# A change to a kernel

A Trainium2 kernel in raw Bass. Each change is traced through the code before it is run; then its result is given, and at the end why.

## The inputs

From the reference program:

~~~python
D_MODEL = 1024
BATCH = 1
SEQ = 256
DEPTH = 2
N_DENSE = (DEPTH + 1) // 2
N_MOE = DEPTH // 2
MLA_HEADS = 8
MLA_NOPE = 64
MLA_ROPE = 32
MLA_QK = MLA_NOPE + MLA_ROPE
MLA_V = 64
MLA_Q_RANK = D_MODEL // 4
MLA_KV_RANK = D_MODEL // 4
ROPE_BASE = 10000.0
Q_BLOCK = 128
GLA_HEADS = 4
GLA_DK = 64
GLA_DV = 128
GLA_GATE_RANK = 16
GLA_TAU = 16.0
GLA_CHUNK = 16
POOL_WINDOWS = (2, 4, 8, 16)
POOL_GROUP = 128
POOL_WIDTH = 4 * POOL_GROUP
N_BRANCH = 3
BRANCH_WIDTH = 512
D_FF = 2816
N_EXPERTS = 8
TOP_K = 2
D_EXPERT = 1408
EPS = 1e-6
IN_SPLITS = (MLA_Q_RANK, MLA_KV_RANK, MLA_ROPE,
             GLA_HEADS * GLA_DK, GLA_HEADS * GLA_DK, GLA_HEADS * GLA_DV, GLA_GATE_RANK, GLA_HEADS * GLA_DV,
             POOL_WIDTH, N_BRANCH * D_MODEL)
D_IN = sum(IN_SPLITS)
kernel_name = 'hybrid_mla_gla_pool_gated_moe'
_drawn_inputs = setup_inputs
def setup_inputs(seed: int = 0) -> dict:
    key = jax.random.key(seed)
    ks = jax.random.split(key, 32)
    f32 = jnp.float32
    def w(k, shape, fan_in):
        return jax.random.normal(k, shape, f32) * fan_in ** -0.5
    def gain(k, shape):
        return 1.0 + 0.05 * jax.random.normal(k, shape, f32)
    x = jax.random.normal(ks[0], (BATCH, SEQ, D_MODEL), f32)
    offset = jax.random.randint(ks[1], (BATCH, 1), 0, 1024, dtype=jnp.int32)
    positions = jnp.arange(SEQ, dtype=jnp.int32)[None, :] + offset
    return {
        'x': x,
        'positions': positions,
        'g_mix': gain(ks[2], (DEPTH, D_MODEL)),
        'w_in': w(ks[3], (DEPTH, D_MODEL, D_IN), D_MODEL),
        'g_cq': gain(ks[4], (DEPTH, MLA_Q_RANK)),
        'w_uq': w(ks[5], (DEPTH, MLA_Q_RANK, MLA_HEADS * MLA_QK), MLA_Q_RANK),
        'g_ckv': gain(ks[6], (DEPTH, MLA_KV_RANK)),
        'w_ukv': w(ks[7], (DEPTH, MLA_KV_RANK, MLA_HEADS * (MLA_NOPE + MLA_V)), MLA_KV_RANK),
        'g_qk_q': gain(ks[8], (DEPTH, MLA_QK)),
        'g_qk_k': gain(ks[9], (DEPTH, MLA_QK)),
        'w_gla_gate_up': w(ks[10], (DEPTH, GLA_GATE_RANK, GLA_HEADS * GLA_DK), GLA_GATE_RANK),
        'b_gla_gate': 0.1 * jax.random.normal(ks[11], (DEPTH, GLA_HEADS * GLA_DK), f32),
        'g_gla_out': gain(ks[12], (DEPTH, GLA_DV)),
        'w_pool': w(ks[13], (DEPTH, len(POOL_WINDOWS), POOL_GROUP, POOL_GROUP), POOL_GROUP),
        'pool_scale': gain(ks[14], (DEPTH, POOL_WIDTH)),
        'w_branch': w(ks[15], (DEPTH, N_BRANCH, BRANCH_WIDTH, D_MODEL), BRANCH_WIDTH),
        'w_out': w(ks[16], (DEPTH, D_MODEL, D_MODEL), D_MODEL),
        'g_ffn': gain(ks[17], (DEPTH, D_MODEL)),
        'w_ffn_gate': w(ks[18], (N_DENSE, D_MODEL, D_FF), D_MODEL),
        'w_ffn_up': w(ks[19], (N_DENSE, D_MODEL, D_FF), D_MODEL),
        'w_ffn_down': w(ks[20], (N_DENSE, D_FF, D_MODEL), D_FF),
        'w_router': w(ks[21], (N_MOE, D_MODEL, N_EXPERTS), D_MODEL),
        'w_exp_gate': w(ks[22], (N_MOE, N_EXPERTS, D_MODEL, D_EXPERT), D_MODEL),
        'w_exp_up': w(ks[23], (N_MOE, N_EXPERTS, D_MODEL, D_EXPERT), D_MODEL),
        'w_exp_down': w(ks[24], (N_MOE, N_EXPERTS, D_EXPERT, D_MODEL), D_EXPERT),
    }
def setup_inputs(seed=0):
    import zlib
    import numpy as np
    out = dict(_drawn_inputs(seed))
    spreads = {}
    factors = {'g_cq': 3.548, 'g_ckv': 2.795, 'g_qk_q': 4.46, 'g_qk_k': 4.525}
    for name, (base, spread) in spreads.items():
        noise = np.random.default_rng([zlib.crc32(name.encode()), seed]).standard_normal(out[name].shape)
        drawn = base * np.exp(spread * noise) if base else spread * noise
        out[name] = __import__('jax').numpy.asarray(drawn.astype(out[name].dtype))
    for name, factor in factors.items():
        out[name] = (out[name] * factor).astype(out[name].dtype)
    return out
~~~

## The kernel

This version passes the check below. Parts that the changes do not touch are left out, as marked.

~~~python
import concourse.bass as bass
from concourse import mybir
from contextlib import ExitStack
import numpy as np
D, T, DEPTH, P = 1024, 256, 2, 128
KD = D // P
TT = T // P
H, NOPE, ROPE, DV = 8, 64, 32, 64
QK = NOPE + ROPE
HALF = ROPE // 2
RANK = D // 4
KR = RANK // P
GH, GDK, GDV, GRANK, GC = 4, 64, 128, 16, 16
TAU = 16.0
LEVELS = 8
# ... lines 16 to 19 left out
DFF, NE, DE = 2816, 8, 1408
# ... lines 21 to 32 left out
UF = DE
FT = UF // P
GROUPS = [(0, 3), (3, 3), (6, 3), (9, 2)]
UNIT_LOADS = ["G0", "U0", "G1", "U1", "D0", "G2", "U2", "D1", "G3", "U3", "D2", "D3"]
NDENSE = DFF // UF
CAP, FEW = 96, 64
SMALL = (3, 6)
PASSES = -(-T // FEW)
HALVES = 2 * len(UNIT_LOADS)
NSPLIT, ESPLIT = 3, 4
# ... lines 43 to 45 left out
EGROUPS = [(0, 4), (4, 4), (8, 3)]
EDOWN = [(0, 3), (3, 3), (6, 2), (8, 3)]
EORDER = ["G0", "U0", "G1", "U1", "G2", "D0", "U2", "D1", "D2", "D3"]
EPIECES = []
for _name in EORDER:
    _g = int(_name[1])
    if _name[0] == "D":
        EPIECES += [(_name, _g, half, 0) for half in range(2)]
# ... lines 54 to 56 left out
assert len(EPIECES) == HALVES
U_LAST = {g: max(j for j, x in enumerate(EPIECES) if x[0] == f"U{g}") for g in range(len(EGROUPS))}
EXPERT_AFTER = {U_LAST[0]: [("gu", 0)], 8: [("tr", 0)], U_LAST[1]: [("gu", 1)], 14: [("tr", 1)], 15: [("tr", 2)],
                U_LAST[2]: [("gu", 2)], 19: [("tr", 3)]}
FEW_AFTER = {2: [("fold", 0)], 4: [("folded", 0)], U_LAST[0]: [("hide", 0)], 8: [("tr", 0), ("fold", 1)], 10: [("folded", 1)],
             U_LAST[1]: [("hide", 1)], 13: [("fold", 2)], 14: [("tr", 1)], 15: [("tr", 2), ("folded", 2)], U_LAST[2]: [("hide", 2)],
# ... lines 63 to 68 stand in the diff
BATCHES = [(0, 2), (2, 3), (5, 3)]
FIXED = BATCHES[0][1]
BATCH_IN = {1: 1, 4: 2}
TSLOT = (0, 1, 2, 3, 4, 0, 1, 2)
BATCH_AFTER = {j: k for k, j in enumerate((6, 7, 9, 10, 12, 13, 16, 18))}
# ... lines 74 to 80 stand in the diff
def expert_after(e, j):
    what = list((FEW_AFTER if e in SMALL else EXPERT_AFTER).get(j, ()))
    if e == 1 and j == INFO_AFTER:
        what.append(("info", 0))
# ... lines 85 to 87 left out
def lag(e):
    return FEW_LAG if e in SMALL else ESPLIT
def rows_before(e):
    return e + len([x for x in SMALL if x < e])
def slot_runs(batch):
    e0, ne = BATCHES[batch]
    runs = []
    for e in range(e0, e0 + ne):
        if e not in SMALL and runs and runs[-1][-1] not in SMALL and TSLOT[e] == TSLOT[runs[-1][-1]] + 1:
# ... lines 97 to 101 left out
for _i, _e in enumerate(tuple(range(FIXED)) + SMALL + tuple(e for e in range(FIXED, NE) if e not in SMALL)):
    RANK_AT[_e] = _i
def slots_of(e):
    return FEW if e in SMALL else CAP
def rows_at(e):
    return FIRST_ROWS if e == 0 else lag(e) - 1
def fold_no(r, e, g):
    return len(EGROUPS) * (len(SMALL) * r + SMALL.index(e)) + g
def place_aux():
# ... lines 111 to 114 left out
    for e in range(NE):
        for j in range(HALVES):
            for what, x in expert_after(e, j):
                if what == "info":
                    take(("info", 0), 0)
                elif what == "tr":
                    take(("tr", e, x), x % 2)
                elif what == "gather":
# ... lines 123 to 129 left out
SLOT, NSLOT = 3072, 4
# ... lines 131 to 143 left out
NL = len(LOADS)
# ... lines 145 to 152 left out
SPLIT = list(W_IN) + GATE_LOADS + BRANCH_LOADS + OUT_LOADS
# ... lines 154 to 157 left out
PIECE_WORDS = {x: KD // (2 if x in HALF_K else 1) // PIECES * W_IN[x][1] if x in W_IN else 512 for x in SPLIT}
# ... lines 159 to 165 left out
def filled(segment, s):
    mixer, per = len(range(s, NL, NSLOT)), len(UNIT_LOADS) // NSLOT
    return [0, 0, mixer, NDENSE * per][segment]
def half_place(kind, j):
    if kind:
        d = EPIECES[j][0][0] == "D"
        first = j - j % 2 if d else j
        same = [x for x in range(first % (2 * NSLOT), HALVES, 2 * NSLOT) if x % 2 == 0 or EPIECES[x][0][0] != "D"]
        return first % 2, len(same), same.index(first)
    i = j // 2
    half = 0 if UNIT_LOADS[i][0] == "D" else j % 2
    same = [x for x in range(i % NSLOT, len(UNIT_LOADS), NSLOT) if half == 0 or UNIT_LOADS[x][0] != "D"]
    return half, len(same), same.index(i)
# ... lines 179 to 203 left out
def hybrid_trunk(nc, A, out):
# ... lines 205 to 209 left out
    with ctx:
# ... lines 211 to 216 left out
        def sem(name):
            if name not in sems:
                sems[name] = ctx.enter_context(nc.semaphore(name))
            return sems[name]
        ring = sb("ring", [P, NSLOT, SLOT])
# ... lines 222 to 232 left out
        _, latT_hi = over(("lat_low", [P, 1024], F32), ("latT_hi", [P, 2 * KR, T], F32R))
# ... lines 234 to 266 left out
        _, yA_hi, yA_lo = over(("scr_low", [P, 2048], F32), ("yA_hi", [P, KB, T], F32R), ("yA_lo", [P, KB, T], F32R))
# ... lines 268 to 274 left out
        _, yB_hi, yB_lo = over(("qk_low", [P, 2048], F32), ("yB_hi", [P, KB, T], F32R), ("yB_lo", [P, KB, T], F32R))
        y_parts = {0: (yA_hi, yA_lo), 2: (yB_hi, yB_lo), 1: (yA_hi, yA_lo)}
        psel, _, pall = over(("psel", [P, TT, NE, CAP], F32R), ("qk_mid", [P, 512], F32), ("pall", [P, TT, NE, CAP], F32R))
# ... lines 278 to 337 left out
        _, rt8, rf8, msel, wt = (us[:, P + i * TT * NE:P + (i + 1) * TT * NE].rearrange("p (a e) -> p a e", a=TT)
                                 for i in range(5))
# ... lines 340 to 366 left out
        PS = ctx.enter_context(nc.psum_tensor("PS", [P, 8, 512], F32))
# ... lines 368 to 379 left out
        def expert_unit(n):
            return 1, n
        def norm_block(w, a, c):
            return 4 * w + (a + 2 * c if w % 2 else 2 * a + c)
        def sum_no(g, t, up):
            g0, gn = GROUPS[g]
            return 2 * g0 + (gn if up else 0) + t - g0
        SUMS = {sum_no(g, t, up): (up, t) for g, (g0, gn) in enumerate(GROUPS) for t in range(g0, g0 + gn) for up in (0, 1)}
        def sum_bank(n):
            return (n + 3) % DB
        def sum_taken(eng, u, n):
            up, t = SUMS[n]
            eng.wait_ge(sem("up_added" if up else "gate_added"), FT * u + t + 1)
        def half_buffer(unit, j):
            kind, n = unit
            if kind == 0:
                return j % NSPLIT, HALVES // NSPLIT * n + j // NSPLIT + 1
            b = j % ESPLIT
            return b, (HALVES // NSPLIT * NDENSE if b < NSPLIT else 0) + HALVES // ESPLIT * n + j // ESPLIT + 1
        def split_parts(unit, j):
            b, _ = half_buffer(unit, j)
            words, _ = half_words(unit[0], j)
            if b < NSPLIT:
                return w_hi[:, b, 0:words], w_lo[:, b, 0:words]
            return w_hi_last[:, 0, 0:words], w_lo_last[:, 0, 0:words]
        def wait_hi(eng, u, j):
            b, n = half_buffer(u, j)
            eng.wait_ge(sem(f"hi_ready{b}"), n)
        def wait_lo(eng, u, j):
            b, n = half_buffer(u, j)
            eng.wait_ge(sem(f"lo_ready{b}"), n)
        def wait_used(eng, u, j):
            b, n = half_buffer(u, j)
            eng.wait_ge(sem(f"split_used{b}"), n)
        def half_words(kind, j):
            if kind:
                name, g, k0, nk = EPIECES[j]
                if name[0] == "D":
                    n = EDOWN[g][1] * D // 2
                    return n, k0 * (SLOT // 2)
                return nk * EGROUPS[g][1] * P, (j % 2) * (SLOT // 2)
            gn = GROUPS[int(UNIT_LOADS[j // 2][1])][1]
            n = gn * D // 2
            return n, (j % 2) * n
        def by_columns(j):
            gn = EDOWN[-1][1]
            i = j // 2
# ... lines 427 to 438 stand in the diff
                act.activation(in_columns(split_parts(u, j)[0]), by_columns(j), ACT.Copy).then_inc(sem(f"hi_ready{b}"), 1)
                return
            words, w0 = half_words(u[0], j)
            act.activation(split_parts(u, j)[0], ring[:, i % NSLOT, w0:w0 + words], ACT.Copy)\
               .then_inc(sem(f"hi_ready{b}"), 1)
        def rest_lo(dve, u, j, columns=False):
            b, _ = half_buffer(u, j)
            wait_hi(dve, u, j)
            if columns:
                hi, lo = (in_columns(x) for x in split_parts(u, j))
                dve.tensor_tensor(lo, by_columns(j), hi.bitcast(F32), SUB).then_inc(sem(f"lo_ready{b}"), 1)
                return
            words, w0 = half_words(u[0], j)
            hi, lo = split_parts(u, j)
            dve.tensor_tensor(lo, ring[:, (j // 2) % NSLOT, w0:w0 + words], hi.bitcast(F32), SUB).then_inc(sem(f"lo_ready{b}"), 1)
        def rest_half(dve, u, j, part):
            b, _ = half_buffer(u, j)
            wait_hi(dve, u, j)
            words, w0 = half_words(u[0], j)
            n = words // 2
            hi, lo = (x[:, part * n:(part + 1) * n] for x in split_parts(u, j))
            ins = dve.tensor_tensor(lo, ring[:, (j // 2) % NSLOT, w0 + part * n:w0 + (part + 1) * n], hi.bitcast(F32), SUB)
            if part:
                ins.then_inc(sem(f"lo_ready{b}"), 1)
        def wait_aux_full(eng, b, n):
            eng.wait_ge(sem(f"aux_full{b}"), n + 1)
        def wait_aux_free(eng, b, n):
            if not isinstance(n, int) or n > 0:
                eng.wait_ge(sem(f"aux_free{b}"), n)
        PER = len(UNIT_LOADS) // NSLOT
        def gate_no(L, i):
            return 2 * NBR * L + i // 2
        def piece_done(eng, L, name, p):
# ... lines 472 to 475 left out
            last = SPLIT[y]
            if p < PIECES - 1 or last in OPEN:
                eng.wait_ge(sem("piece_used"), sum(USED) * before + sum(USED[:y]) + p + 1)
            elif last in GATE_LOADS:
                eng.wait_ge(sem("gate_full1"), gate_no(before, int(last[1:])) + 1)
            else:
                _, full, _, n = use(before, READER[last])
                eng.wait_ge(full, n + 1)
# ... lines 484 to 505 left out
        def _(sp):
            x_rows = A["x"].rearrange("b (a p) d -> p (b a) d", p=P)
            sp.dma_start(x_tok[:, 0, 0:512], x_rows[:, 0, 0:512]).then_inc(sem("x_in0"), 16)
# ... lines 509 to 511 left out
            def mixer_read(L, name):
                if name in SPLIT:
                    sp.wait_ge(sem("m_lo_ready"), piece_no(L, name, PIECES - 1) + 1)
                    return
                if name in LATENT:
                    sp.wait_ge(sem("latent_lo_ready"), latent_no(L, name, PIECES - 1) + 1)
                    return
                _, full, _, n = use(L, LAST_USE[name])
                sp.wait_ge(full, n + 1)
            def unit_read(u, i):
                wait_lo(sp, u, 2 * i + 1)
            def mixer_load(L, name):
                s, _ = slot_of(L, name)
                i = LOADS.index(name)
                if i == NSLOT - 1 and L == 0:
                    sp.wait_ge(use(-1, "par")[1], 1)
# ... lines 528 to 531 left out
                def put(src, cols, first=0):
                    kk = src.shape[0] // P
                    dst = ring[:, s, first:first + kk * cols].rearrange("p (k c) -> p k c", k=kk)
                    sp.dma_start(dst, kp(src)).then_inc(sem(f"slot_full{s}"), 16)
                if name == "va" and L == 0:
                    c0, cn = W_IN[name]
                    half = KD // 2 * cn
                    for p in range(2):
                        sp.dma_start(ring[:, s, p * half // 2:(p + 1) * half // 2].rearrange("p (k c) -> p k c", k=KD // 4),
                                     kp(w_in[L, p * D // 4:(p + 1) * D // 4, c0:c0 + cn])).then_inc(sem(f"va_piece{p}"), 16)
                        if p == 0:
                            sp.dma_start(x_tok[:, 0, 512:D], x_rows[:, 0, 512:D]).then_inc(sem("x_in2"), 16)
                    put(w_in[L, D // 2:D, c0:c0 + cn], cn, half)
                elif name in HALF_K:
# ... lines 546 to 548 left out
                elif name in W_IN:
                    c0, cn = W_IN[name]
                    put(w_in[L, :, c0:c0 + cn], cn)
                elif name == "uq":
                    put(w_uq[L], H * QK)
                elif name == "ukv":
                    put(w_ukv[L], H * (NOPE + DV))
                elif name == "pool":
                    dst = ring[:, s, 0:NG * P].rearrange("p (g c) -> p g c", g=NG)
                    sp.dma_start(dst, A["w_pool"][L].rearrange("g p c -> p g c")).then_inc(sem(f"slot_full{s}"), 16)
                elif name[:2] == "br":
                    n, hf = int(name[2]), int(name[3])
                    put(A["w_branch"][L, n, :, hf * 512:(hf + 1) * 512], 512)
                elif name in GATE_LOADS:
# ... lines 563 to 567 left out
            def unit_loads(kind, wg, wu, wd, x, uo):
                wg, wu, wd = wg[x], wu[x], wd[x]
                for i, name in enumerate(UNIT_LOADS):
                    s = i % NSLOT
                    g0, gn = GROUPS[int(name[1])]
                    words, _ = half_words(0, 2 * i)
                    if i >= NSLOT:
                        unit_read((kind, uo), i - NSLOT)
                    elif isinstance(uo, int) and uo == 0:
                        mixer_read(kind, LOADS[max(x for x in range(NL) if x % NSLOT == i)])
                    else:
                        unit_read((kind, uo - 1), len(UNIT_LOADS) - NSLOT + i)
                    for half in range(2):
                        dst = ring[:, s, half * words:(half + 1) * words]
                        if name[0] == "D":
                            if half:
                                src = wd[g0 * P:(g0 + gn) * P, :].rearrange("(k p) c -> p k c", p=P)
                                dst = ring[:, s, 0:gn * D].rearrange("p (k c) -> p k c", k=gn)
                                sp.dma_start(dst, src).then_inc(sem(f"half_full{s}0"), 16)
                        else:
                            w = wg if name[0] == "G" else wu
# ... lines 589 to 595 stand in the diff
                    if down and j % 2:
                        continue
# ... lines 598 to 604 stand in the diff
                        before = HALVES - 2 * NSLOT + of
                        wait_lo(sp, (1, uo - 1), before | 1 if again and EPIECES[before][0] == EORDER[-1] else before)
                    words, w0 = half_words(1, j)
                    if down:
                        g0, gn = EDOWN[g]
                        src = wd[g0 * P:(g0 + gn) * P, :].rearrange("(k p) c -> p k c", p=P)
                        dst = ring[:, s, 0:gn * (SLOT // gn)].rearrange("p (k c) -> p k c", k=gn)[:, :, 0:D]
                    else:
                        g0, gn = EGROUPS[g]
                        src = (wg if name[0] == "G" else wu)[k0 * P:(k0 + nk) * P, g0 * P:(g0 + gn) * P]
                        src = src.rearrange("(k p) c -> p k c", p=P)
                        dst = ring[:, s, w0:w0 + words].rearrange("p (k c) -> p k c", k=nk)
                    sp.dma_start(dst, src).then_inc(sem(f"half_full{s}{half}"), 16)
            for i, name in enumerate(LOADS):
                mixer_load(0, name)
                if i == 0:
                    sp.dma_start(x_tok[:, 1, :], x_rows[:, 1, :]).then_inc(sem("x_in1"), 16)
                if i == 1:
                    sp.wait_ge(sem("cleared"), 2)
                    for pname, n in PARAMS[1:]:
# ... lines 625 to 627 left out
                        sp.dma_start(ring[r0:r0 + n, NSLOT - 1, 0:wide], src).then_inc(sem("params_in"), 16)
                    sp.wait_ge(sem("rows_cleared"), 1)
                    sp.dma_start(wgu[0:GRANK, :, :], A["w_gla_gate_up"].rearrange("l r c -> r l c")).then_inc(sem("gu_in"), 16)
                    sp.dma_start(wr[:, :, :], A["w_router"][0].rearrange("(k p) e -> p k e", p=P)).then_inc(sem("router_in"), 16)
                if i == 2:
                    for a in range(TT):
                        sp.dma_start(posi[:, a:a + 1], A["positions"][:, a * P:(a + 1) * P].rearrange("b p -> p b"))\
                          .then_inc(sem("pos_in"), 16)
                    for x, g in enumerate(("g_qk_q", "g_qk_k")):
                        for L in range(DEPTH):
                            sp.dma_start(grope[:, x, L, :], A[g][L:L + 1, NOPE:QK].broadcast_to([P, ROPE]))\
# ... lines 639 to 642 left out
            unit_loads(0, fg, fu, fd, 0, 0)
            with sp.Fori(1, NDENSE) as i:
                unit_loads(0, fg, fu, fd, i, i)
# ... lines 646 to 665 stand in the diff
                bank, full, free, n = use(L, name)
                if n >= 1:
                    pe.wait_ge(free, n)
# ... lines 669 to 673 left out
            def wslot(s, kk, cols):
                return ring[:, s, 0:kk * cols].rearrange("p (k c) -> p k c", k=kk)
# ... lines 676 to 704 left out
            def by_pieces(L, name, groups, x_hi=h_hi, x_lo=h_lo, k0=0, total=KD, ahead={}, opening={}):
                cols = W_IN[name][1] if name in W_IN else 512
                per = PIECE_WORDS[name] // cols
                for p in range(PIECES):
# ... lines 709 to 713 left out
                    for g, (full, dsts) in enumerate(groups):
                        if p == 0 and g in opening:
                            opening[g]()
                        for x, (dst, c0, m, a) in enumerate(dsts):
                            for k in range(per):
                                kt = k0 + p * per + k
# ... lines 720 to 729 left out
            def token_after_token(L, name, dsts, fulls, x_hi=h_hi, x_lo=h_lo, k0=0, total=KD, between={}, source=None):
                cols = W_IN[name][1] if name in W_IN else 512
                per = PIECE_WORDS[name] // cols
                for a in range(TT):
                    for p in range(PIECES):
# ... lines 735 to 740 left out
                        for k in range(per):
                            kt = k0 + p * per + k
# ... lines 743 to 768 left out
            pe.transpose(PS[:, 6, 0:KD], ring[0:KD, NSLOT - 1, 0:P], ident[0:KD, 0:KD]).then_inc(sem("first_gain_full"), 1)
            def parameters():
                pe.wait_ge(sem("params_in"), 16 * (len(PARAMS) - 1))
                bank, full = begin(-1, "par")
                pe.transpose(bank[:, 0:NPAR], ring[0:NPAR, NSLOT - 1, 0:P], ident[0:NPAR, 0:NPAR]).then_inc(full, 1)
            def mixer(L):
# ... lines 775 to 882 left out
                def near(v):
# ... lines 884 to 890 left out
                    for d in range(2):
                        for a in range(1 if v == LEVELS else TT):
                            for c, (bank, full) in enumerate(banks):
# ... lines 894 to 902 left out
                                else:
                                    o, half = (2 * d + a) * 64, P if v < LEVELS - 1 else 64
# ... lines 905 to 1000 left out
                w0 = [begin(L, f"w0{a}") for a in range(TT)]
# ... lines 1002 to 1012 left out
            def used(mm, u, j):
                mm.then_inc(sem(f"split_used{half_buffer(u, j)[0]}"), 1)
            def parts(u, j):
# ... lines 1016 to 1018 left out
                nk = EPIECES[j][3] if u[0] else KD // 2 * (UNIT_LOADS[j // 2][0] != "D")
# ... lines 1020 to 1022 left out
            def dense(u, first=False):
# ... lines 1024 to 1036 left out
                for j in range(HALVES):
# ... lines 1038 to 1058 left out
                    else:
                        up = name[0] == "U"
                        for t in range(g0, g0 + gn):
# ... lines 1062 to 1069 left out
                            for k in range(KD // 2):
                                kt = (j % 2) * KD // 2 + k
# ... lines 1072 to 1077 left out
                            if j % 2 == 1 and t < g0 + gn - 1:
                                mm.then_inc(sem("ups_full" if up else "gates_full"), 1)
# ... lines 1080 to 1169 left out
            def turn(r, e, n, g):
                b, uses = aux_use(r, "tr", e, g)
                g0, gn = EDOWN[g]
                of = [next(x for x, (t0, tn) in enumerate(EGROUPS) if t0 <= t < t0 + tn) for t in range(g0, g0 + gn)]
                pe.wait_ge(sem("hide_ready"), len(EGROUPS) * n + of[-1] + 1)
                wait_aux_free(pe, b, uses)
                for i in range(gn):
# ... lines 1177 to 1181 left out
                    mm = pe.transpose(PS[:, 4 + b, i * CAP:(i + 1) * CAP], hide[0:CAP, of[i] % 2, c0:c0 + P], ident[0:CAP, 0:CAP])
# ... lines 1183 to 1192 left out
            def row_scales(r):
                pe.wait_ge(sem("psel_ready"), 4 * r + 2)
                pe.wait_ge(sem("rsp_ready"), 2)
                for e in range(FIXED):
# ... lines 1197 to 1200 left out
            def expert(r, e, n):
# ... lines 1202 to 1208 left out
                def last_down(n, j):
                    c = j % 2
                    g0, gn = EDOWN[-1]
                    hi, lo = parts(expert_unit(n), j)
# ... lines 1213 to 1216 left out
                    used(mm, expert_unit(n), j)
# ... lines 1218 to 1224 left out
                hTe_hi, hTe_lo = hTe[:, TSLOT[e], 0, :, :], hTe[:, TSLOT[e], 1, :, :]
                hTe_few = few_tokens(e)
                for j in range(HALVES):
# ... lines 1228 to 1234 stand in the diff
                    if name[0] == "D":
                        if j % 2 == 0:
                            b, uses = aux_use(r, "tr", e, g)
                            wait_aux_free(pe, b, uses + 1)
                        if name == "D0" and j % 2 == 0 and not (isinstance(n, int) and n == 0):
                            pe.wait_ge(sem("first_ready"), n)
                            pe.wait_ge(sem("second_ready"), n)
                        if name == "D0" and j % 2 == 0 and isinstance(n, int) and n == 0:
                            pe.wait_ge(sem("routing_known"), ROUTING_KNOWN["order_known"])
                        if last:
                            last_down(n, j)
                            continue
                        for x in range(gn):
# ... lines 1248 to 1250 left out
                            if e in SMALL:
                                mm = two(PS[:, 6 + c, :], hdT_few[:, t, :, :], hi[:, w], lo[:, w], t == 0, t == FT - 1)
                                continue
                            mm = three(PS[0:CAP, 6 + c, :], hdT_hi[:, t, :], hdT_lo[:, t, :], hi[:, w], lo[:, w],
                                       t == 0, t == FT - 1)
                    else:
# ... lines 1257 to 1264 stand in the diff
                                continue
                            mm = three(PS[0:CAP, 2 * (g % 2) + up, 0:gn * P], hTe_hi[:, kt, :], hTe_lo[:, kt, :],
                                       hi[:, k, :], lo[:, k, :], kt == 0, kt == KD - 1)
                    used(mm, expert_unit(n), j)
                    if e == 0 and j == 3:
                        row_scales(r)
                        if isinstance(r, int):
                            expert_counts()
                    for what, x in expert_after(e, j):
# ... lines 1274 to 1277 left out
                        elif what == "info":
                            row_info(r)
                        elif what == "gather":
                            gather(r, BATCH_IN[e], x)
            def one_pass(r):
                n = r * NE
                if not isinstance(r, int):
# ... lines 1285 to 1287 left out
                for pair in range(KD // 2):
                    early = isinstance(r, int) and pair < EARLY_PAIRS
# ... lines 1290 to 1299 left out
        def _(pool):
            step = Chain(pool, sem("pool_step"))
            pool.memset(zb[:], 0.0).then_inc(sem("cleared"), 1)
            pool.memset(ring[:, NSLOT - 1, 0:P], 0.0).then_inc(sem("cleared"), 1)
# ... lines 1304 to 1466 left out
        def _(act):
# ... lines 1468 to 1502 left out
            def squared(w, a):
                if w == 0:
                    act.wait_ge(sem(f"x_in{a}"), 16)
                    if a == 0:
                        act.wait_ge(sem("x_in2"), 16)
                if a:
                    act.wait_ge(sem("squared"), 2 * w + 1)
                act.activation(squares, x_tok[:, a, :], ACT.Square, accum_out=ssn[:, a:a + 1]).then_inc(sem("squared"), 1)
            def roots(w):
                act.wait_ge(sem("squared"), 2 * w + 2)
                act.activation(inv_rms(w), ssn[:, :], ACT.Sqrt, bias=eps[:, 0:1], scale=1.0 / D).then_inc(sem("rn_ready"), 1)
# ... lines 1514 to 1792 left out
            def rows_out(r, e, n):
# ... lines 1794 to 1800 left out
                wait_used(act, expert_unit(n), HALVES - 1 if e < NE - 1 else HALVES - 2)
                act.activation(ye[0:rows, e % 2, 0:512], PS[0:rows, 6, :], ACT.Copy, scale=rw[0:rows, e:e + 1]).then_inc(sem("first_ready"), 1)
                if e in SMALL:
                    act.activation(ye[:, e % 2, 512:1024], PS[:, 7, :], ACT.Copy, scale=rw[:, e:e + 1]).then_inc(sem("second_ready"), 1)
            def fold(r, e, n, g):
                x = fold_no(r, e, g)
                wait_used(act, expert_unit(n), max(j for j, y in enumerate(EPIECES) if y[0] == f"G{g}"))
                if isinstance(x, int) and x == 0:
                    act.wait_ge(sem("residual_out"), 16 * TT)
                    for half in range(2):
                        act.activation(shift[:, half, :], ident[:, (1 - half) * FEW:(2 - half) * FEW], ACT.Copy)
                else:
                    act.wait_ge(sem("folded"), x)
                words = EGROUPS[g][1] * P
                act.activation(folds[:, g % 2, 0:words], PS[:, 2 * (g % 2), 0:words], ACT.Copy).then_inc(sem("fold_full"), 1)
            def gate_high(r, e, n, g):
# ... lines 1817 to 1819 left out
                if e == FIXED and g == 0:
                    act.wait_ge(sem("rows_known"), r + 1)
                if e in SMALL:
                    act.wait_ge(sem("folded"), fold_no(r, e, g) + 1)
                else:
                    wait_used(act, expert_unit(n), U_LAST[g])
                if g or not (isinstance(n, int) and n == 0):
# ... lines 1827 to 1830 left out
            def expert(r, e, n):
                for j in range(HALVES + 1):
                    if e > 0 and j == rows_at(e - 1):
                        rows_out(r, e - 1, n - 1)
                    for what, g in expert_after(e, j - lag(e)):
                        if what == "fold":
                            fold(r, e, n, g)
                        elif what in ("gu", "folded"):
                            gate_high(r, e, n, g)
                        elif what == "tr":
# ... lines 1841 to 1844 left out
                            if e in SMALL:
                                act.activation(hdT_few[:, g0:g0 + gn, 0, :], turned_rows, ACT.Copy)\
                                   .then_inc(sem("hdT_hi_ready"), 1)
                                continue
# ... lines 1849 to 1864 stand in the diff
                    act.wait_ge(sem("routing_known"), ROUTING_KNOWN["logit_gap"])
                    act.activation(rsm[:, 2:4], rsm[:, 0:2], ACT.Exp).then_inc(sem("scalar_set"), 1)
                    act.activation(warmth, eps[:, 0:1], ACT.Silu)
# ... lines 1868 to 1877 left out
        def _(dve):
# ... lines 1879 to 2006 left out
            def mixer(L):
# ... lines 2008 to 2020 left out
                if L:
                    gained(w, 0, 0), gained(w, 0, 1)
                    low(w, 0, 0), low(w, 0, 1)
                    wait_used(dve, dense_unit(NDENSE - 1), HALVES - 1)
# ... lines 2025 to 2345 left out
            def dense(u, first=False):
                def sum_full(g, t, up):
                    if t < GROUPS[g][1] - 1:
                        dve.wait_ge(sem("ups_full" if up else "gates_full"),
                                    (FT - len(GROUPS)) * u + sum(x[1] - 1 for x in GROUPS[:g]) + t + 1)
                    else:
                        wait_used(dve, dense_unit(u), HALF_OF[f"{'GU'[up]}{g}"] + 1)
# ... lines 2353 to 2423 left out
            def rows_out(r, e, n):
# ... lines 2425 to 2431 left out
                wait_used(dve, expert_unit(n), HALVES - 1)
                dve.tensor_scalar(ye[0:rows, e % 2, 512:1024], PS[0:rows, 7, :], rw[0:rows, e:e + 1], None, MUL)\
                   .then_inc(sem("second_ready"), 1)
            def row_info(r):
# ... lines 2436 to 2444 left out
                for e in SMALL:
# ... lines 2446 to 2450 left out
            def expert(r, e, n):
                for j in range(HALVES + 1):
                    if e > 0 and j == rows_at(e - 1) and e - 1 not in SMALL:
# ... lines 2454 to 2456 left out
                    if j == SCALES_AT + 1 and e == 0 and isinstance(r, int):
                        top_inverse()
                    if e == 0 and j == SORTED_AT and isinstance(r, int):
# ... lines 2460 to 2462 left out
                    if j in (FIRST_ROWS_AT, FIRST_ROWS_AT + 2) and e == 1:
                        if j == FIRST_ROWS_AT and isinstance(r, int):
                            dve.wait_ge(sem("places_known"), 1)
                        elif j == FIRST_ROWS_AT:
                            next_places()
                        all_rows((j - FIRST_ROWS_AT) // 2)
                    for what, g in expert_after(e, j - lag(e)):
                        if what in ("gu", "hide"):
                            g0, gn = EGROUPS[g]
                            dve.wait_ge(sem("sile_ready"), len(EGROUPS) * n + g + 1)
                            if what == "hide":
                                wait_used(dve, expert_unit(n), U_LAST[g])
# ... lines 2475 to 2477 left out
                        elif what == "tr":
# ... lines 2479 to 2482 left out
                            if e in SMALL:
                                dve.tensor_tensor(hdT_few[:, g0:g0 + gn, 1, :], turned_rows,
                                                  hdT_few[:, g0:g0 + gn, 0, :].bitcast(F32), SUB).then_inc(sem(f"aux_free{b}"), 1)
                                continue
                            dve.tensor_tensor(hdT_lo[:, g0:g0 + gn, :], turned_rows,
                                              hdT_hi[:, g0:g0 + gn, :].bitcast(F32), SUB).then_inc(sem(f"aux_free{b}"), 1)
                        elif what == "info":
# ... lines 2490 to 2496 stand in the diff
                dve.wait_ge(sem("constants"), 1 + HALF + 3 + 1)
                step(dve.tensor_copy(counts, PS[:, LOGIT_BANKS[1], NE:2 * NE]))
                step(dve.tensor_tensor(key, counts, key_off, ADD))
# ... lines 2500 to 2508 left out
                dve.tensor_copy(order[:, FIXED:NE], expert_at[:, FIXED:NE]).then_inc(sem("routing_known"), 1)
            def sorted_selected(r, a):
                where = pos_placed if isinstance(r, int) else pos_left
                selected(a, FIXED, NE - FIXED, where)
# ... lines 2513 to 2516 left out
            def scales(r):
                dve.wait_ge(sem("rsl_full"), r + 1)
                dve.tensor_reduce(rsl[0:CAP, 0:FIXED], PS[0:CAP, 6, 0:2 * FIXED].rearrange("p (e s) -> p e s", s=2), AX.X, ADD)\
                   .then_inc(sem("rsl_ready"), 1)
            def most_rows():
# ... lines 2522 to 2527 stand in the diff
                dve.wait_ge(sem("scalar_set"), SCALAR_SET["top_exp"])
                step(dve.tensor_scalar(rsm[:, 4:6], rsm[:, 2:4], 1.0, None, ADD))
                dve.reciprocal(rsm[:, 4:6], rsm[:, 4:6]).then_inc(sem("routing_known"), 1)
# ... lines 2531 to 2542 left out
            def all_rows(a):
                every_pos = spare[:, 1, :, :]
                for i, e in enumerate(SMALL):
# ... lines 2546 to 2550 left out
            def one_pass(r):
                n = r * NE
                e0, ne = BATCHES[0]
                if not isinstance(r, int):
                    for a in range(TT):
                        selected(a, e0, ne, pos_left)
# ... lines 2557 to 2563 stand in the diff
                    expert(r, e, n + e)
                    if e == 1 and isinstance(r, int):
                        passes()
                rows_out(r, NE - 1, n + NE - 1)
# ... lines 2568 to 2573 left out
class Chain:
    def __init__(self, eng, sem):
        self.eng, self.sem, self.n = eng, sem, 0
# ... lines 2577 to 2580 left out
    def wait(self):
        self.eng.wait_ge(self.sem, self.n)
# ... lines 2583 to 2585 left out
def kernel(**inputs):
# ... lines 2587 to 2592 left out
    for name in _INS:
        a = _np.ascontiguousarray(inputs[name])
        arrays[f"in_{name}_dram"] = a
        aps[name] = nc.dram_tensor(f"in_{name}_dram", a.shape, _mybir.dt.from_np(a.dtype), kind="ExternalInput").ap()
    out = nc.dram_tensor("out_dram", (1, T, D), _mybir.dt.float32, kind="ExternalOutput").ap()
# ... lines 2598 to 2600 left out
~~~

## The check

Each version is built for the chip and then run in the instruction-level simulator with its race detector on. The run must end, and the outputs must be finite and agree with the reference within bounds. A version can fail by a data race, a semaphore race, a deadlock, NaN or inf, wrong values, a read of memory that it has not written, or a refusal by the build. The simulator fills memory that was never written with NaN and refuses most reads of bytes that still belong to an earlier tile.

## Change 1, to the kernel above

~~~diff
--- before.py
+++ after.py
@@ -63,6 +63,9 @@
              20: [("tr", 3)]}
 FEW_LAG = 3
 SCALES_AT, SORTED_AT = 7, 13
+WHOLE = (4, 7, 10)
+def as_stored(n, e, j):
+    return isinstance(n, int) and e in SMALL and j in WHOLE
 INFO_AFTER = 5
 FIRST_ROWS_AT = 1
 RW = 4
@@ -74,7 +77,7 @@
 TSLOTS = 5
 FIRST_ROWS = 10
 LOGIT_BANKS = (6, 7)
-EARLY, EARLY_PAIRS = 4, 3
+EARLY, EARLY_PAIRS = 5, 3
 LEAD_ZEROS = (3, 3, 2)
 DB = 4
 ROWS_DONE = NE + 1 + len(SMALL)
@@ -427,12 +430,15 @@
             return ring[:, i % NSLOT, 0:gn * D].rearrange("p (k h c) -> p k h c", k=gn, h=2)[:, :, j % 2, :]
         def in_columns(x):
             return x.rearrange("p (k c) -> p k c", k=EDOWN[-1][1])
+        def wait_landed(eng, j, kind, n):
+            i = j // 2
+            half, per, place = half_place(kind, j)
+            dense_per = half_place(0, next(x for x in range(HALVES) if x // 2 % NSLOT == i % NSLOT and half_place(0, x)[0] == half))[1]
+            eng.wait_ge(sem(f"half_full{i % NSLOT}{half}"), 16 * (per * n + dense_per * NDENSE * kind + place + 1))
         def round_hi(act, u, j, kind, n, columns=False):
             b, uses = half_buffer(u, j)
             i = j // 2
-            half, per, place = half_place(kind, j)
-            dense_per = half_place(0, next(x for x in range(HALVES) if x // 2 % NSLOT == i % NSLOT and half_place(0, x)[0] == half))[1]
-            act.wait_ge(sem(f"half_full{i % NSLOT}{half}"), 16 * (per * n + dense_per * NDENSE * kind + place + 1))
+            wait_landed(act, j, kind, n)
             if not isinstance(uses, int) or uses > 1:
                 act.wait_ge(sem(f"split_used{b}"), uses - 1)
             if columns:
@@ -589,7 +595,7 @@
                             rows = slice(half * D // 2, (half + 1) * D // 2)
                             src = w[rows, g0 * P:(g0 + gn) * P].rearrange("(k p) c -> p k c", p=P)
                             sp.dma_start(dst.rearrange("p (k c) -> p k c", k=KD // 2), src).then_inc(sem(f"half_full{s}{half}"), 16)
-            def expert_loads(wg, wu, wd, x, uo, again=False):
+            def expert_loads(wg, wu, wd, x, uo, e, again=False):
                 wg, wu, wd = wg[x], wu[x], wd[x]
                 for j, (name, g, k0, nk) in enumerate(EPIECES):
                     down = name[0] == "D"
@@ -598,7 +604,11 @@
                     s, half = j // 2 % NSLOT, j % 2
                     of = j + 1 if down else j
                     if of >= 2 * NSLOT:
-                        wait_lo(sp, (1, uo), of - 2 * NSLOT)
+                        for gone in range(j - 2 * NSLOT, of - 2 * NSLOT + 1):
+                            if as_stored(uo, e, gone):
+                                wait_used(sp, (1, uo), gone)
+                            elif gone == of - 2 * NSLOT or as_stored(uo, e, gone + 1):
+                                wait_lo(sp, (1, uo), gone)
                     elif isinstance(uo, int) and uo == 0:
                         mixer_read(1, LOADS[max(x for x in range(NL) if x % NSLOT == s)])
                     else:
@@ -646,20 +656,20 @@
             for name in LOADS:
                 mixer_load(1, name)
             eg, eu, ed = A["w_exp_gate"][0], A["w_exp_up"][0], A["w_exp_down"][0]
-            expert_loads(eg, eu, ed, 0, 0)
+            expert_loads(eg, eu, ed, 0, 0, 0)
             for e in range(1, FIXED):
-                expert_loads(eg, eu, ed, e, e)
+                expert_loads(eg, eu, ed, e, e, e)
             def expert_in(e):
                 return sp.value_load(order[0:1, e:e + 1], min_val=0, max_val=NE - 1)
             sp.wait_ge(sem("routing_known"), ROUTING_KNOWN["order_known"])
             for e in range(FIXED, NE):
-                expert_loads(eg, eu, ed, expert_in(e), e)
+                expert_loads(eg, eu, ed, expert_in(e), e, e)
             sp.wait_ge(sem("routing_known"), ROUTING_KNOWN["passes_known"])
             npass = sp.value_load(npi[0:1, 0:1], min_val=1, max_val=PASSES)
             with sp.If(npass > 1):
                 with sp.Fori(1, npass) as r:
                     for e in range(NE):
-                        expert_loads(eg, eu, ed, expert_in(e) if e >= FIXED else e, r * NE + e, again=True)
+                        expert_loads(eg, eu, ed, expert_in(e) if e >= FIXED else e, r * NE + e, e, again=True)
         @block.tensor
         def _(pe):
             def begin(L, name):
@@ -1228,7 +1238,7 @@
                     name, g, k0, nk = EPIECES[j]
                     g0, gn = (EDOWN if name[0] == "D" else EGROUPS)[g]
                     last = e == NE - 1 and name == EORDER[-1]
-                    if not last:
+                    if not last and not as_stored(n, e, j):
                         hi, lo = parts(expert_unit(n), j)
                     if e == 0 and name == "G0":
                         first_gathered(r, -(-(k0 + nk) // 2))
@@ -1257,8 +1267,19 @@
                         up = name[0] == "U"
                         if k0 == 0 and not up and (g == 2 or not (isinstance(n, int) and n == 0)):
                             pe.wait_ge(sem("hide_ready"), len(EGROUPS) * n + {0: 0, 1: -1, 2: 1}[g])
+                        if as_stored(n, e, j):
+                            wait_landed(pe, j, 1, n)
+                            b, _ = half_buffer(expert_unit(n), j)
+                            words, w0 = half_words(1, j)
+                            stored = ring[:, j // 2 % NSLOT, w0:w0 + words].rearrange("p (k c) -> p k c", k=nk)
                         for k in range(nk):
                             kt = k0 + k
+                            if as_stored(n, e, j):
+                                mm = pe.matmul(PS[:, 2 * (g % 2) + up, 0:gn * P], hTe_few[:, kt, :, :].bitcast(F32), stored[:, k, :],
+                                               start=kt == 0, stop=False)
+                                if k < nk - 1:
+                                    mm.then_inc(sem((f"hi_ready{b}", f"lo_ready{b}")[k]), 1)
+                                continue
                             if e in SMALL:
                                 mm = two(PS[:, 2 * (g % 2) + up, 0:gn * P], hTe_few[:, kt, :, :], hi[:, k, :], lo[:, k, :],
                                          kt == 0, kt == KD - 1)
@@ -1849,16 +1870,17 @@
                             act.activation(hdT_hi[:, g0:g0 + gn, :], turned_rows, ACT.Copy).then_inc(sem("hdT_hi_ready"), 1)
                         elif what == "gather":
                             tokens(r, BATCH_IN[e], g)
-                    if j < HALVES and not (j < EARLY and isinstance(n, int) and n == 0):
+                    if j < HALVES and not as_stored(n, e, j) and not (j < EARLY and isinstance(n, int) and n == 0):
                         round_hi(act, expert_unit(n), j, 1, n, e == NE - 1 and EPIECES[j][0] == EORDER[-1])
             def one_pass(r):
                 n = r * NE
                 for pair in range(KD // 2):
                     first_tokens(r, pair)
                 if isinstance(r, int):
-                    for j in range(NSPLIT, EARLY):
+                    round_hi(act, expert_unit(0), NSPLIT, 1, 0)
+                    squared(2 * DEPTH - 1, 1), roots(2 * DEPTH - 1)
+                    for j in range(NSPLIT + 1, EARLY):
                         round_hi(act, expert_unit(0), j, 1, 0)
-                    squared(2 * DEPTH - 1, 1), roots(2 * DEPTH - 1)
                     act.activation(rsm[:, 10:11], eps[:, 0:1], ACT.Exp)
                     act.wait_ge(sem("rn_set"), 2 * DEPTH)
                     act.activation(rsp[:, :, 0], inv_rms(2 * DEPTH - 1), ACT.Copy).then_inc(sem("rsp_ready"), 1)
@@ -2490,7 +2512,7 @@
                             row_info(r)
                         elif what == "gather":
                             tokens(r, BATCH_IN[e], g)
-                    if j < HALVES and not (j < EARLY and isinstance(n, int) and n == 0):
+                    if j < HALVES and not as_stored(n, e, j) and not (j < EARLY and isinstance(n, int) and n == 0):
                         rest_lo(dve, expert_unit(n), j, e == NE - 1 and EPIECES[j][0] == EORDER[-1])
             def sorted_places():
                 dve.wait_ge(sem("totals_full"), 1)
@@ -2522,6 +2544,8 @@
                 step(dve.tensor_tensor(rsm[:, 0:2], rt8[:, :, 1], rt8[:, :, 0], SUB))
                 inverse(2 * DEPTH - 1)
                 dve.tensor_tensor(rsm[:, 0:2], rsm[:, 0:2], inv_rms(2 * DEPTH - 1), MUL).then_inc(sem("routing_known"), 1)
+                for j in range(ESPLIT, EARLY):
+                    rest_lo(dve, (1, 0), j)
                 dve.wait_ge(sem("rsp_ready"), 1)
                 dve.tensor_tensor(rsp[:, :, 1], inv_rms(2 * DEPTH - 1), rsp[:, :, 0].bitcast(F32), SUB).then_inc(sem("rsp_ready"), 1)
             def top_inverse():
@@ -2557,7 +2581,7 @@
                 for pair in range(KD // 2):
                     first_tokens(r, pair)
                 if isinstance(r, int):
-                    for j in range(2, EARLY):
+                    for j in range(2, ESPLIT):
                         rest_lo(dve, (1, 0), j)
                     most_rows()
                 for e in range(NE):
~~~

### Trace

1. Hunks in the diff's order.
 - `WHOLE = (4, 7, 10)` and `as_stored` select three pieces of the units at positions 3 and 6, in the first pass only.
 - `EARLY` goes from 4 to 5.
 - `wait_landed` is cut out of `round_hi` and waits on `half_full{slot}{half}`.
 - `expert_loads` takes `e`, and its refill waits mix `wait_lo` and `wait_used`. All four call sites pass `e`.
 - PE skips `parts` for stored pieces, waits for the landing, multiplies from `ring` in fp32, and increments `hi_ready{b}` and `lo_ready{b}` itself.
 - ACT skips `round_hi` for them; `squared`/`roots` now sit between the rounding of pieces 3 and 4.
 - DVE skips `rest_lo` for them; `most_rows` gains `rest_lo(dve, (1, 0), 4)`; the earlier loop ends at `ESPLIT`.

2. Piece numbering. A half slot is 1536 words. Groups 0 and 1 take 512 words per k, so 3 k fit; group 2 takes 384, so 4 k fit. The lines that build the G/U pieces are left out, but 4·3 + 2·2 + 8 = 24 agrees with the assert. This gives G0 0-2, U0 3-5, G1 6-8, U1 9-11, G2 12-13, D0 14-15, U2 16-17, D1 18-19, D2 20-21, D3 22-23. Pieces 4, 7 and 10 are the middle ones of U0, G1 and U1. With at most 3 k in a piece and 8 k in three pieces, each holds 2 or 3 k. `FEW_AFTER`, with a fold after 2, agrees with this numbering.

3. Does each stored piece raise both semaphores once? With nk = 3, k=0 increments `hi_ready`, k=1 increments `lo_ready`, and k=2 leaves the loop for `used(mm, ...)`, which increments `split_used`. Each instruction carries one increment. An nk of 2 would lose `lo_ready`. It would need a 3-2-3 split, while a plain step of 3 suggests 3, 3, 2. Splits 3-3-2 and 2-3-3 both have a middle of 3. The exact line is unseen.

4. Are increments from a second engine ordered? Piece 4 has b=0. At e=3 PE waited for `hi_ready0` and `lo_ready0` of piece 0, so both earlier increments are complete before it reaches piece 4. The next ACT increment is piece 8, which waits `split_used0 >= uses - 1`, and that count includes PE's last matmul of piece 4. The Trainium skill's TensorE page says MATMULs complete in program order, so k=0 and k=1 have incremented by then. DVE's piece 8 increment waits for `hi_ready0` of piece 8. The chain is total. Piece 7 (b=3, between 3 and 11) and piece 10 (b=2, between 6 and 14) repeat it. SP's `wait_lo` for piece 0 may overlap PE's increment, but its threshold is reached only by DVE's, which always comes first.

5. Is the split buffer overwritten too soon? ACT's piece 8 writes `w_hi[:, 0]`, last read by PE in piece 0. The split_used count reached by piece 4 lies after that read. DVE's read of hi for piece 0 preceded PE's `lo_ready` wait. Nothing is exposed.

6. Has the ring data landed for PE? Piece 4: i=2, slot 2, half 0, list [4, 12, 20], per 3, place 0. Piece 7: slot 3, half 1, list [7], since 15 and 23 are D pieces; per 1, place 0. Piece 10: slot 1, half 0, list [2, 10, 18], place 1. The formula is the moved one, with kind 1 and n an integer. Each next DMA on the same semaphore is issued only after PE has used the piece, so no later transfer can fill the threshold.

7. Refill waits at e=3.
 - j=12: `gone` = 4, stored, `wait_used`.
 - D0, j=14, of=15: gone=6 passes through `as_stored(uo, e, gone + 1)` and gets `wait_lo`; gone=7 gets `wait_used`. Both halves of slot 3 are covered.
 - D1, j=18, of=19: gone=10 gets `wait_used`; gone=11 gets `wait_lo`.
 - D2, j=20: gone=12 has no wait, gone=13 gets `wait_lo`; DVE takes 12 before 13, and each hi read precedes its lo.
 - j=8, 9, 10, 11, 13, 16, 17 wait on ordinary pieces 0, 1, 2, 3, 5, 8, 9.
 - The next unit's first eight look back to pieces 16-23, none stored. In the runtime loop `uo` is not an integer, so every engine takes the old path.

8. Could the stronger waits close a cycle? Load 12 needs PE past piece 4, which needs rounding only through 3. ACT's fold 0 at its loop j=5 needs PE's piece 2. Load 14 needs PE past 7, with rounding through 6. Load 18 needs PE past 10, with rounding through 9. The transpose after piece 8 needs `hide` 0, done at DVE's loop j=8, and ACT's `folded` 0 at j=7. ACT handles fold 1 at j=11, ahead of `round_hi` 11, and 10 is skipped. None needs load 14 or later. No cycle appears.

9. Operands of the new matmul. Stationary: `hTe_few[:, kt, :, :].bitcast(F32)`, 2·64 = 128 columns. Moving: `stored[:, k, :]`, 512 fp32 columns. Output: one 2 KiB bank, 128 partitions, where `two` writes. Both operands are in SBUF and fp32, assuming `sb`'s default type, whose line is left out. `start=kt == 0` is false for kt 3-5, so earlier bits stay; piece 3, 6 or 9 opened the group. Hi and lo rows times the unsplit weight equal the sum of the two rounded products, so the fold stays valid.

10. `EARLY` = 5. Piece 4 of unit 0 has b=0, uses = 16 + 0 + 1 + 1 = 18, so ACT waits `split_used0 >= 17`, PE's piece 0. PE's piece 0 needs the gathered tokens (ACT and DVE finished `first_tokens` earlier) and the early hi/lo. PE's `row_scales` wait on `rsp_ready` comes only after j=3; pieces 2 and 3 get their lo in `range(2, ESPLIT)` before `most_rows`. So ACT's wait resolves.

11. DVE in `most_rows`: `inverse` needs ACT's `roots`, which now precedes `round_hi` 4. Then `routing_known` is incremented, then `rest_lo` 4 waits on `hi_ready0` 18. ACT afterwards waits `rn_set` and `routing_known`, both raised before DVE's `rest_lo`, and raises `rsp_ready`, which DVE waits for last. Had `squared`/`roots` stayed behind the rounding, the order would still have ended; here it is simply earlier. Both expert loops skip j<5 for n==0, so piece 4 is rounded once. PE lines before the first expert are left out; the printed ones show no dependence on `most_rows`.

12. Weighing. No fault was found. The riskiest new access is PE's direct read of `ring` against SP's refill of slots 2, 3 and 1; it closes with `wait_used(sp, (1, uo), gone)` and, on the landing side, `wait_landed(pe, j, 1, n)`. What remains is the unseen piece split and unseen PE lines before expert 0. The forecast is that the version passes.

Verdict before the run: it passes the check (chance of passing: 87 in 100).

### Result

The version passed the check. It also gave the right result on a Trainium2 chip.

## Why change 1 passed

A near version failed with a data race:

~~~text
RaceCondition: Single-core race (core 0)
WRITE(ring) without proper synchronization with prior op READ(ring) which is PE instruction #4325, but this WRITE is only synchronized with PE instructions through #4318. The current op is SDMA packets on HWDGE queue of SP (qSPDynamicHW) engines 0,1,2,3,4,5,6,7,8,9,10,11,12,13,14,15 (#208 on engine 0).
Prior Instruction I-7303 :  PE Matmult wait:S[half_full10]>=272 out=[dt.float32@PS_set+1536:[[4096, 128], [1, 512]]] in=[dt.float32@ring_set+3072:[[12288, 128], [1, 512]], dt.float32@hTs_set+4992:[[7680, 128], [1, 128]]] start_tensor_calc=False stop_tensor_calc=False tile_size=(128, 128) tile_position=(0, 0)  update:S[hi_ready2]++1
[cut]
~~~

From that version to this one (the hunks that bear on the fault; 6 others are left out):

~~~diff
--- before.py
+++ after.py
@@ -604,8 +604,10 @@
                     s, half = j // 2 % NSLOT, j % 2
                     of = j + 1 if down else j
-                    if of >= 2 * NSLOT and as_stored(e, of - 2 * NSLOT):
-                        wait_used(sp, (1, uo), of - 2 * NSLOT)
-                    elif of >= 2 * NSLOT:
-                        wait_lo(sp, (1, uo), of - 2 * NSLOT)
+                    if of >= 2 * NSLOT:
+                        for gone in range(j - 2 * NSLOT, of - 2 * NSLOT + 1):
+                            if as_stored(uo, e, gone):
+                                wait_used(sp, (1, uo), gone)
+                            elif gone == of - 2 * NSLOT or as_stored(uo, e, gone + 1):
+                                wait_lo(sp, (1, uo), gone)
                     elif isinstance(uo, int) and uo == 0:
                         mixer_read(1, LOADS[max(x for x in range(NL) if x % NSLOT == s)])
~~~

The place that could most easily break is the refill of ring slot 1 by the D1 load, j=18. That one DMA overwrites both halves of the slot, pieces 10 and 11. With e=3 or e=6, piece 10 is now read by PE, while piece 11 is still read by ACT and DVE.

The near version chose one wait from `of - 2 * NSLOT` = 19 - 8 = 11. Piece 11 is not stored, so it waited only for `wait_lo` of 11, which DVE raises and which says nothing of PE's reads of piece 10. Before the change that wait was enough: ACT and DVE were the readers, and DVE takes 10 before 11.

The message names this pair. `ring_set+3072` is slot 1, half 0, `PS_set+1536` is bank 3 (U1), and `hi_ready2` is b=2. `half_full10>=272` is 16·(3·3 + 3·2 + 1 + 1), which gives n=3, piece 10, k=0. SP's write was synchronized with PE only through #4318, before #4325.

Here `for gone in range(j - 2 * NSLOT, of - 2 * NSLOT + 1)` visits 10 and 11, so `wait_used(sp, (1, uo), gone)` covers PE and `wait_lo` covers DVE. The deciding rule comes from the code and the message: a DMA over two pieces must wait for the last reader of each.

The trace in hindsight. The forecast was right. Step 7 decided it: "gone=10 gets `wait_used`; gone=11 gets `wait_lo`" names two waits, and the near version lacked the first of them.

Step 11 is false in "ACT afterwards waits rn_set and routing_known, both raised before DVE's `rest_lo`, and raises `rsp_ready`": in the printed order the copy that raises `rsp_ready` needs only the `rn_set` wait and comes before the `routing_known` wait. Its conclusion stands.

Step 3's piece split, step 9's default type and the PE lines before expert 0 in step 11 rested on left-out lines. The pass settles in the simulator that `lo_ready` was raised for the stored pieces and that the fp32 operands build. The order with `squared`/`roots` behind the rounding was not run.

To carry over. When a reader of a buffer moves to another engine, list every piece that each later DMA overwrites and check that its waits cover the last reader of each one, not only of the highest-numbered piece.
